# A change to a kernel

A Trainium2 kernel in raw Bass. Each change is traced through the code before it is run; then its result is given, and at the end why.

## The inputs

From the reference program:

~~~python
D_MODEL = 1024
BATCH = 1
SEQ = 512
DEPTH = 2
HEAD_DIM = 64
A_HEADS = 8
A_Q_RANK = 256
A_KV_RANK = 128
A_NOPE_DIM = 64
A_ROPE_DIM = 32
A_V_DIM = 64
B_HEADS = 8
B_BRANCHES = ((128, 1), (512, 4), (2048, 16))
C_HEADS = 16
GRID_W = 64
NA_ROWS = 8
NA_COLS = 16
NA_COL_BLOCK = 16
NA_BAND = NA_COL_BLOCK + NA_COLS
D_FF = -(-8 * D_MODEL // (3 * 256)) * 256
ROPE_THETA = 10000.0
EPS = 1e-6
Q_BLOCK = 128
NEG_INF = -1e30
N_EVEN = (DEPTH + 1) // 2
N_ODD = DEPTH // 2
EVEN_IN_COLS = A_Q_RANK + A_KV_RANK + A_ROPE_DIM + 3 * B_HEADS * HEAD_DIM
EVEN_OUT_ROWS = A_HEADS * A_V_DIM + B_HEADS * HEAD_DIM
ODD_WIDTH = C_HEADS * HEAD_DIM
kernel_name = "hybrid_mla_dilated_neighbourhood_encoder"
_drawn_inputs = setup_inputs
def setup_inputs(seed: int = 0) -> dict:
    key = jax.random.key(seed)
    ks = jax.random.split(key, 20)
    f32 = jnp.float32
    def w(k, shape, fan_in):
        return jax.random.normal(k, shape, f32) * fan_in ** -0.5
    def gain(k, shape):
        return 1.0 + 0.05 * jax.random.normal(k, shape, f32)
    return {
        "x": jax.random.normal(ks[0], (BATCH, SEQ, D_MODEL), f32),
        "ev_norm": gain(ks[1], (N_EVEN, D_MODEL)),
        "ev_w_in": w(ks[2], (N_EVEN, D_MODEL, EVEN_IN_COLS), D_MODEL),
        "ev_q_norm": gain(ks[3], (N_EVEN, A_Q_RANK)),
        "ev_w_q_up": w(ks[4], (N_EVEN, A_Q_RANK, A_HEADS * (A_NOPE_DIM + A_ROPE_DIM)), A_Q_RANK),
        "ev_kv_norm": gain(ks[5], (N_EVEN, A_KV_RANK)),
        "ev_w_kv_up": w(ks[6], (N_EVEN, A_KV_RANK, A_HEADS * (A_NOPE_DIM + A_V_DIM)), A_KV_RANK),
        "ev_w_out": w(ks[7], (N_EVEN, EVEN_OUT_ROWS, D_MODEL), EVEN_OUT_ROWS),
        "od_norm": gain(ks[8], (N_ODD, D_MODEL)),
        "od_w_qkv": w(ks[9], (N_ODD, D_MODEL, 3 * ODD_WIDTH), D_MODEL),
        "od_rpb": 0.02 * jax.random.normal(ks[10], (N_ODD, C_HEADS, 2 * NA_ROWS - 1, 2 * NA_COLS - 1), f32),
        "od_w_out": w(ks[11], (N_ODD, ODD_WIDTH, D_MODEL), ODD_WIDTH),
        "ffn_norm": gain(ks[12], (DEPTH, D_MODEL)),
        "ffn_w_gate": w(ks[13], (DEPTH, D_MODEL, D_FF), D_MODEL),
        "ffn_w_up": w(ks[14], (DEPTH, D_MODEL, D_FF), D_MODEL),
        "ffn_w_down": w(ks[15], (DEPTH, D_FF, D_MODEL), D_FF),
        "final_norm": gain(ks[16], (D_MODEL,)),
    }
def setup_inputs(seed=0):
    import zlib
    import numpy as np
    out = dict(_drawn_inputs(seed))
    spreads = {}
    factors = {'ev_norm': 4.368,
     'ev_q_norm': 8.0,
     'ev_kv_norm': 6.103,
     'od_norm': 4.986,
     'od_rpb': 21.808}
    for name, (base, spread) in spreads.items():
        noise = np.random.default_rng([zlib.crc32(name.encode()), seed]).standard_normal(out[name].shape)
        drawn = base * np.exp(spread * noise) if base else spread * noise
        out[name] = __import__('jax').numpy.asarray(drawn.astype(out[name].dtype))
    for name, factor in factors.items():
        out[name] = (out[name] * factor).astype(out[name].dtype)
    return out
~~~

## The kernel

This version passes the check below. Parts that the changes do not touch are left out, as marked.

~~~python
from contextlib import ExitStack
import concourse.bass as bass
from concourse import mybir
F32 = mybir.dt.float32
F32R = mybir.dt.float32r
ALU = mybir.AluOpType
ACT = mybir.ActivationFunctionType
AX = mybir.AxisListType.X
P = 128
S = 512
DM = 1024
KT = DM // P
HD = 64
NOPE, ROPE = 64, 32
QA = NOPE + ROPE
QR, KVR = 256, 128
DFF = 2816
FT = DFF // P
A_PAIRS = B_PAIRS = 4
C_PAIRS = 8
RING = 4
EPS = 1e-6
STREAM = {
# ... lines 24 to 34 left out
PER = {k: v[0] for k, v in STREAM.items()}
STEP_CHUNKS = {k: v[1] // v[2] for k, v in STREAM.items()}
STEP_TILES = {k: v[3] for k, v in STREAM.items()}
CHUNK0, TILE0 = {}, {}
_c = _t = 0
for _k, (_per, _n, _steps, _tiles) in STREAM.items():
    CHUNK0[_k], TILE0[_k] = _c, _t
# ... lines 42 to 45 left out
    if phase in ("d0", "d1"):
# ... lines 47 to 53 left out
WIDE_OFF = [128, 64, 0]
BAND = 256
WIDE = 384
def build(nc, xT, gains, consts, tabA, tabB, lnc, cmask, bias, streams, out):
    ctx = ExitStack()
    with ctx:
        def sb(name, shape, dt=F32):
            return ctx.enter_context(nc.sbuf_tensor(name, shape, dt))
        def sem(name):
            return ctx.enter_context(nc.semaphore(name))
# ... lines 64 to 71 left out
        cst = sb("cst", [P, 2, P])
        tabs = sb("tabs", [P, 10 * S])
        p = sb("p", [P, 4, S])
        rq = sb("rq", [P, S])
        rk = sb("rk", [P, S])
        sw = sb("sw", [P, S])
# ... lines 78 to 86 stand in the diff
        mean, root, rinv = small[:, 48:52], small[:, 52:56], small[:, 56:60]
# ... lines 88 to 99 left out
        o_hi = part(24 * S, 8 * S).rearrange("p (k s) -> p k s", k=8)
        o_lo = part(32 * S, 8 * S).rearrange("p (k s) -> p k s", k=8)
        h_hi = part(0, FT * S).rearrange("p (k s) -> p k s", k=FT)
        h_lo = part(FT * S, FT * S).rearrange("p (k s) -> p k s", k=FT)
# ... lines 104 to 106 left out
        wide = tabs[:, 0:2 * WIDE].rearrange("p (h w) -> p h w", h=2)
# ... lines 108 to 116 stand in the diff
        w_hi_ready, square_done, root_done, xn_hi_done, exp_done, pt_hi_done, vT_done, v_hi_done, o1_done, \
# ... lines 118 to 132 stand in the diff
        n_tiles = 0
# ... lines 134 to 139 stand in the diff
            if name == "kv":
                return [vT[:]]
# ... lines 142 to 148 left out
        SLOTS, SPAN = 8, 15
        NTILES = {"a": 8, "b": 8, "c": 4}
        GAP = {"a": 1, "b": 1, "c": 2}
        PAIR0 = {"a": 0, "b": A_PAIRS, "c": 8}
# ... lines 153 to 164 left out
        def tau(kind, pair):
# ... lines 166 to 178 stand in the diff
                if name == "a0":
                    for c in range(n):
                        if c >= RING:
                            sp.wait_ge(w_lo_ready, c - RING + 1)
                        sp.dma_start(w_raw[:, c % RING, 0:per * P], src[c]).then_inc(landed[c % RING], 16)
# ... lines 184 to 199 left out
        def _(pe):
            mm = nc.tensor.matmul
            def weight_tile(phase, c0, n, bank, rhs, first, final, cols=P):
                per = PER[phase]
                if n % per == 0:
                    pe.wait_ge(w_lo_ready, c0 + (n // per + 1))
                s, o = (n // per) % RING, (n % per) * P
                a, b = w_hi[:, s, o:o + cols], w_lo[:, s, o:o + cols]
                r_hi, r_lo = rhs
                dst = ps[0:cols, bank, :]
# ... lines 210 to 221 stand in the diff
                              start=True, stop=True)
                last.then_inc(rbc_done, 1)
            def xn(k):
                return xn_hi[:, k, :], xn_lo[:, k, :]
# ... lines 226 to 267 left out
            def outputs(kind, pair, u):
# ... lines 269 to 285 left out
                else:
                    q0 = (u % 2) * 2 * P
                    for kt in range(4):
# ... lines 289 to 291 left out
                        last = mm(o, v, pt_lo[:, qs], start=False, stop=(kt == 3))
                last.then_inc(pv_done, 1)
            def project(kind, pair, s):
                step = pair - PAIR0[kind]
                c0 = step * STEP_CHUNKS[kind] + CHUNK0[kind]
                later = not isinstance(pair, int) or pair > 0
                if kind == "a":
# ... lines 299 to 304 stand in the diff
                        if later:
# ... lines 306 to 308 left out
                    elif s == 4:
                        pe.wait_ge(rope_t_done, pair * 2 + 1)
                        weight_tile("a", c0, 4, PJ, cn(2), True, True)
                    elif s == 5:
                        pe.wait_ge(rope_t_done, pair * 2 + 2)
                        weight_tile("a", c0, 6, PJ + 1, cn(2), True, True)
# ... lines 315 to 320 stand in the diff
                        pe.wait_ge(staged, pair * 2)
                    if m == 16:
                        pe.wait_ge(v_lo_done, pair * 2)
# ... lines 324 to 335 left out
            def heads(before, kind, pair, after):
                for s in range(SLOTS):
                    if before:
                        work(before, pair - 1, s + SLOTS)
# ... lines 340 to 346 stand in the diff
                        project(kind, p0, s)
                heads(before, kind, p0, kind)
                with pe.Fori(p0 + 1, p0 + n - 1) as pair:
                    heads(kind, kind, pair, kind)
                heads(kind, kind, p0 + n - 1, after)
# ... lines 352 to 402 stand in the diff
        def _(act):
            def copy(out, in_, scale=1.0):
                return nc.scalar.activation(out, in_, ACT.Copy, scale=scale)
            def split(phase, step, k):
                per, w = PER[phase], PER[phase] * P
                c = step * STEP_CHUNKS[phase] + (CHUNK0[phase] + k)
                act.wait_ge(landed[k % RING], chunk_bytes(phase, step, k))
                if isinstance(step, int):
                    if c >= RING:
                        act.wait_ge(tile_used, USED[c - RING])
                else:
                    K = STEP_CHUNKS[phase]
                    j = k - RING
                    back = through(phase, j) if j >= 0 else through(phase, j + K) - STEP_TILES[phase]
                    act.wait_ge(tile_used, step * STEP_TILES[phase] + (TILE0[phase] + back))
                copy(w_hi[:, k % RING, 0:w], w_raw[:, k % RING, 0:w]).then_inc(w_hi_ready, 1)
# ... lines 419 to 438 stand in the diff
                    act.wait_ge(pt_done, tau(kind, pair) + (t + 1))
                    nc.scalar.activation(p[:, t % 4, :], ps[:, SC + t % 2, :], ACT.Exp, bias=mn[:, t:t + 1], scale=-1.0,
# ... lines 441 to 485 left out
            def project(kind, pair, s):
# ... lines 487 to 523 left out
                else:
                    if s == 7:
                        scores_used(4)
                        tiles(16)
                        copy(k_hi[:, 0, :], ps[:, PJ, :])
# ... lines 529 to 537 stand in the diff
                    exps(kind, pair, t)
# ... lines 539 to 549 left out
            def heads(before, kind, pair, after, ahead=None):
                for s in range(SLOTS):
# ... lines 552 to 562 left out
                    if ahead and s >= 4:
                        split(ahead, 0, s - 4)
            def pairs(kind, n, before, after, ahead=None):
# ... lines 566 to 572 stand in the diff
                    heads(kind, kind, pair, kind)
                heads(kind, kind, p0 + n - 1, after, ahead)
# ... lines 575 to 655 stand in the diff
            def low(out, full, high):
                return tt(out, full, high.bitcast(F32), sub)
            def split(phase, step, k):
# ... lines 659 to 673 stand in the diff
                    gk = gain[:, GAIN[name] + k:GAIN[name] + k + 1]
                    if name == "fin":
                        nc.vector.scalar_tensor_tensor(out=src, in0=src, scalar=gk, in1=ps[:, SC + 1, :], op0=mul,
                                                       op1=mul).then_inc(fin_done, 1)
                        continue
                    if g0 + k >= 4:
# ... lines 680 to 685 stand in the diff
                if kind == "a":
                    nc.vector.tensor_reduce(mn[:, t:t + 1], o, AX, ALU.min).then_inc(min_done, 1)
# ... lines 688 to 725 left out
            def project(kind, pair, s):
# ... lines 727 to 731 left out
                if kind == "a":
                    if s in (2, 3):
                        h, dst = s - 2, (rq, rk)[s - 2]
                        tiles(2 * (h + 1))
                        tt(dst[0:QA, :], ps[0:QA, PJ + h, :], tA[0:QA, 0, :], mul)
# ... lines 737 to 744 stand in the diff
                        low(q_lo[0:QA, h, :], (rq, rk)[h][0:QA, :], q_hi[0:QA, h, :])
# ... lines 746 to 752 left out
                if s in (7, 8):
# ... lines 754 to 758 left out
                    if kind == "b":
                        low(q_lo[r, h, :], rk[r, :], q_hi[r, h, :]).then_inc(staged, 1)
                    else:
# ... lines 762 to 770 stand in the diff
                    turned(kind, pair, t)
# ... lines 772 to 799 left out
            def pairs(kind, n, before, after, ahead=None):
# ... lines 801 to 807 stand in the diff
                    heads(kind, kind, pair, kind)
                heads(kind, kind, p0 + n - 1, after, ahead)
                if after is None:
                    for j in range(SLOTS, SPAN):
                        work(kind, p0 + n - 1, j)
            def pads():
                for t in (q_hi, q_lo):
# ... lines 815 to 839 stand in the diff
                    dve.wait_ge(silu_done, f + (layer * FT + 1 + CR_SILU))
                    dve.wait_ge(tile_used, f * 16 + (TILE0[phase] + 16))
                    if not isinstance(f, int) or f + layer > 0:
                        dve.wait_ge(hid_lo_done, f + layer * FT)
                    tt(rk[:], ps[:, 1, :], rq[:], mul).then_inc(hid_done, 1)
# ... lines 845 to 874 stand in the diff
            dve.wait_ge(kpe_done, 2)
            tt(of[r, :], to[r, :], of[r, :], add).then_inc(kpe_done, 1)
            dve.wait_ge(stage_hi_done, 1)
# ... lines 878 to 912 stand in the diff
                for k, (hi, lo) in enumerate(norm_dst(name)):
                    pool.wait_ge(xn_hi_done, g0 + k + 1)
                    tt(lo, p[:, (g0 + k) % 4, :], hi.bitcast(F32), sub).then_inc(xn_done, 1)
            def normalise(kind, pair, t):
                pool.wait_ge(rden_done, tau(kind, pair) + (t + 1))
# ... lines 918 to 921 left out
            def biases(pair, h):
                for kind in range(3):
                    last = tt(bt[:, h, kind, :], cm[:, kind, :], wide[:, h, WIDE_OFF[kind]:WIDE_OFF[kind] + BAND], sub)
                last.then_inc(bias_ready, 1)
# ... lines 926 to 931 stand in the diff
                    tt(sw[:], sw[:], tB[:, 2 * m + 1, :], mul).then_inc(rope_m_done, 1)
                    pool.wait_ge(rope_m_done, (pair - 4) * 2 + (m + 1))
                    pool.wait_ge(rope_t_done, pair * 2 + (m + 1))
                    dst = (rq, rk)[m][:]
                    tt(dst, dst, sw[:], add).then_inc(rope_done, 1)
                if kind == "c" and s == 0:
                    pool.wait_ge(bias_ready, (pair - 8) * 2)
                    load_biases(pair)
                if kind == "c" and s in (3, 7):
                    h = s // 4
                    pool.wait_ge(bias_landed, (pair - 7) * 16)
                    pool.wait_ge(min_done, tau(kind, pair) + (2 * h - 2))
                    biases(pair, h)
# ... lines 945 to 957 left out
            def out_low(kind, pair):
                pool.wait_ge(o_hi_done, pair + 1)
                k = pair - 8 if kind == "c" else pair
                dst, hi = o_lo[:, bass.ds(k, 1), :], o_hi[:, bass.ds(k, 1), :]
                tt(dst, of[:].rearrange("p (k s) -> p k s", k=1), hi.bitcast(F32), sub).then_inc(o_lo_done, 1)
            def pairs(kind, n, before, after):
                p0 = PAIR0[kind]
                if kind == "c":
                    pool.wait_ge(cmask_landed, 16)
# ... lines 967 to 972 stand in the diff
                heads(kind, kind, p0 + n - 1, after)
# ... lines 974 to 1019 stand in the diff
    if a.shape[1] < P:
        a = np.concatenate([a, np.zeros((a.shape[0], P - a.shape[1]), a.dtype)], axis=1)
    return [a[k * P:(k + 1) * P] for k in range(a.shape[0] // P)]
# ... lines 1023 to 1028 left out
def _layout(i):
    import numpy as np
    ar = np.arange
    nat = (ar(S) % 8) * 64 + ar(S) // 8
    w_in, q_up, kv_up = i["ev_w_in"][0], i["ev_w_q_up"][0], i["ev_w_kv_up"][0]
# ... lines 1034 to 1040 stand in the diff
            c = h * QA
# ... lines 1042 to 1049 left out
    t["c"] = sum([_rows(i["od_w_qkv"][0], m * DM + pr * P + ar(P)) for pr in range(8) for m in (1, 0, 2)], [])
# ... lines 1051 to 1056 stand in the diff
    for name, a in (("ev", i["ev_norm"][0]), ("f0", i["ffn_norm"][0]), ("od", i["od_norm"][0]),
# ... lines 1058 to 1085 left out
    for kind, j in enumerate((0, 1, 3)):
# ... lines 1087 to 1116 left out
~~~

## The check

Each version is built for the chip and then run in the instruction-level simulator with its race detector on. The run must end, and the outputs must be finite and agree with the reference within bounds. A version can fail by a data race, a semaphore race, a deadlock, NaN or inf, wrong values, a read of memory that it has not written, or a refusal by the build. The simulator fills memory that was never written with NaN and refuses most reads of bytes that still belong to an earlier tile.

## Change 1, to the kernel above

~~~diff
--- before.py
+++ after.py
@@ -78,9 +78,10 @@
         vT = sb("vT", [P, S])
         to = sb("to", [P, S])
         of = sb("of", [P, S])
-        acc = sb("acc", [P, S])
+        sq = sb("sq", [P, S])
         small = sb("small", [P, 64])
         ps = ctx.enter_context(nc.psum_tensor("ps", [P, 8, S], F32))
+        squares = [sw, sq]
         ident, ones = cst[:, 0, :], cst[:, 1, :]
         PJ, SC, PTB, OB = 0, 3, 5, 7
         mn, den, rden = small[:, 0:16], small[:, 16:32], small[:, 32:48]
@@ -108,9 +109,10 @@
         cm = tabs[:, 2 * WIDE:2 * WIDE + 3 * BAND].rearrange("p (k w) -> p k w", k=3)
         bt = tabs[:, 1536:1536 + 6 * BAND].rearrange("p (h k w) -> p h k w", h=2, k=3)
         landed = [sem(f"landed{s}") for s in range(RING)]
-        x_landed, gain_landed, cst_landed, tabA_landed, tabB_landed, lnc_landed, cmask_landed, bias_landed, \
+        x_landed = [sem(f"x_landed{h}") for h in range(4)]
+        gain_landed, cst_landed, tabA_landed, tabB_landed, lnc_landed, cmask_landed, bias_landed, \
             vsh_landed, vsh2_landed = [sem(n) for n in (
-                "x_landed gain_landed cst_landed tabA_landed tabB_landed lnc_landed cmask_landed bias_landed "
+                "gain_landed cst_landed tabA_landed tabB_landed lnc_landed cmask_landed bias_landed "
                 "vsh_landed vsh2_landed").split()]
         tile_used, ss_done, rbc_done, score_done, pt_done, vt_done, pv_done = [sem(n) for n in (
             "tile_used ss_done rbc_done score_done pt_done vt_done pv_done").split()]
@@ -118,15 +120,16 @@
             o_hi_done, c_done, swap_done, stage_hi_done, silu_done, hid_hi_done = [sem(n) for n in (
                 "w_hi_ready square_done root_done xn_hi_done exp_done pt_hi_done vT_done v_hi_done o1_done "
                 "o_hi_done c_done swap_done stage_hi_done silu_done hid_hi_done").split()]
-        w_lo_ready, mean_done, diag_done, rinv_done, xf_done, min_done, rden_done, pt_lo_done, v_lo_done, o2_done, \
+        w_lo_ready, square2_done, mean_done, diag_done, rinv_done, xf_done, min_done, rden_done, pt_lo_done, v_lo_done, o2_done, \
             rope_t_done, staged, kpe_done, pads_done, hid_done, res_done, fin_done, minima_go = [sem(n) for n in (
-                "w_lo_ready mean_done diag_done rinv_done xf_done min_done rden_done pt_lo_done v_lo_done o2_done "
+                "w_lo_ready square2_done mean_done diag_done rinv_done xf_done min_done rden_done pt_lo_done v_lo_done o2_done "
                 "rope_t_done staged kpe_done pads_done hid_done res_done fin_done minima_go").split()]
-        acc_zero, acc_done, xn_done, norm_done, rope_m_done, rope_done, o_lo_done, bias_ready, hid_lo_done = [
+        xn_done, norm_done, rope_m_done, rope_done, o_lo_done, bias_ready, hid_lo_done = [
             sem(n) for n in (
-                "acc_zero acc_done xn_done norm_done rope_m_done rope_done o_lo_done bias_ready hid_lo_done").split()]
+                "xn_done norm_done rope_m_done rope_done o_lo_done bias_ready hid_lo_done").split()]
         stored = sem("stored")
         CR_EXP, CR_PT, CR_PV, CR_PTL, CR_OLO, CR_SILU, CR_HID, CR_RES = 2, 4, 2, 2, 1, 1, 1, 2
+        SQUARES = {"eo": 7, "d0": 15, "oo": 23, "d1": 31}
         NORMS = ["ev", "q", "kv", "f0", "od", "f1", "fin"]
         WIDTH = {"ev": 8, "q": 2, "kv": 1, "f0": 8, "od": 8, "f1": 8, "fin": 8}
         END = {}
@@ -134,6 +137,8 @@
         for name in NORMS:
             n_tiles += WIDTH[name]
             END[name] = n_tiles
+        PROBS = {"eo": 8 * (A_PAIRS + B_PAIRS) + CR_PTL, "oo": 8 * (A_PAIRS + B_PAIRS) + 4 * C_PAIRS + CR_PTL}
+        PROBS["d0"], PROBS["d1"] = PROBS["eo"], PROBS["oo"]
         def norm_src(name):
             if name == "q":
                 return [rq[:], rk[:]]
@@ -166,13 +171,15 @@
             return pair * 4 + 32 if kind == "c" else pair * 8
         def outputs_ahead(kind, pair):
             return pair * 2 + 16 if kind == "c" else pair * 4
+        first_squares = [p[:, 0, :], rq, p[:, 1, :], rk, p[:, 2, :], vT, p[:, 3, :], to]
         block = ctx.enter_context(nc.Block())
         @block.sync
         def _(sp):
-            for h in range(2):
-                sp.dma_start(x[:, 4 * h:4 * h + 4, :], xT[:, 4 * h:4 * h + 4, :]).then_inc(x_landed, 16)
+            for h in range(4):
+                sp.dma_start(x[:, 2 * h:2 * h + 2, :], xT[:, 2 * h:2 * h + 2, :]).then_inc(x_landed[h], 16)
+                if h == 0:
+                    sp.dma_start(cst[:], consts).then_inc(cst_landed, 16)
             sp.dma_start(gain[:], gains).then_inc(gain_landed, 16)
-            sp.dma_start(cst[:], consts).then_inc(cst_landed, 16)
             for name in STREAM:
                 per, n = STREAM[name][0:2]
                 base, src = CHUNK0[name], streams[name]
@@ -210,12 +217,12 @@
                 mm(dst, a, r_hi, start=first, stop=False)
                 mm(dst, a, r_lo, start=False, stop=False)
                 mm(dst, b, r_hi, start=False, stop=final).then_inc(tile_used, 1)
+            def square_sum(src, first=False, final=False):
+                for t in range(4):
+                    last = mm(ps[:, SC, t:t + 1], src[:, t * P:(t + 1) * P], ones[:, 0:1], start=(first and t == 0),
+                              stop=(final and t == 3))
+                last.then_inc(ss_done, 1)
             def norm(n):
-                name = NORMS[n]
-                pe.wait_ge(acc_done, END[name])
-                for t in range(4):
-                    last = mm(ps[:, SC, t:t + 1], acc[:, t * P:(t + 1) * P], ones[:, 0:1], start=True, stop=True)
-                last.then_inc(ss_done, 1)
                 pe.wait_ge(diag_done, n + 1)
                 for t in range(4):
                     last = mm(ps[:, SC + 1, t * P:(t + 1) * P], ones, of[:, t * P:(t + 1) * P],
@@ -299,6 +306,8 @@
                     if s == 1:
                         if later:
                             pe.wait_ge(vT_done, pair)
+                        else:
+                            pe.wait_ge(xn_done, END["kv"])
                         for k in range(2):
                             weight_tile("a", c0, k, PJ, cn(k), k == 0, k == 1)
                     elif s == 2:
@@ -315,6 +324,8 @@
                     return
                 m0 = sum(FILL[kind][:s])
                 for m in range(m0, m0 + FILL[kind][s]):
+                    if m < KT and isinstance(pair, int) and pair == 8:
+                        pe.wait_ge(xn_done, END["f0"] + m + 1)
                     if m == 0 and isinstance(pair, int) and pair == A_PAIRS:
                         pe.wait_ge(vT_done, pair)
                     if m == 8:
@@ -340,7 +351,7 @@
                     work(kind, pair, s)
                     if after:
                         project(after, pair + 1, s)
-            def pairs(kind, n, before, after):
+            def pairs(kind, n, before, after, early=None):
                 p0 = PAIR0[kind]
                 if before is None:
                     for s in range(SLOTS):
@@ -352,51 +363,99 @@
                 if after is None:
                     for j in range(SLOTS, SPAN):
                         work(kind, p0 + n - 1, j)
-            def columns(phase, m0, nk, rhs):
-                with pe.Fori(0, 4) as i:
+                        for m in range(2):
+                            early(2 * (j - SLOTS) + m)
+            def columns(phase, m0, sq0, nk, rhs, step0):
+                half = PER[phase] * STEP_CHUNKS[phase] // 2
+                def tile(i, u):
+                    for k in range(nk):
+                        weight_tile(phase, i * STEP_CHUNKS[phase] + CHUNK0[phase], u * half + k, PTB + u, rhs(k),
+                                    k == 0, k == nk - 1)
+                def squares_of(m, u, first=False, final=False):
+                    pe.wait_ge(square_done, m + (sq0 + 1))
+                    square_sum(squares[u], first, final)
+                step0()
+                pe.wait_ge(pt_lo_done, PROBS[phase])
+                tile(1, 0)
+                squares_of(0, 0, first=True)
+                squares_of(1, 1)
+                tile(1, 1)
+                squares_of(2, 0)
+                with pe.Fori(2, 4) as i:
                     for u in range(2):
                         pe.wait_ge(res_done, i * 2 + (m0 + u + 1))
-                        for k in range(nk):
-                            n = u * PER[phase] * STEP_CHUNKS[phase] // 2 + k
-                            weight_tile(phase, i * STEP_CHUNKS[phase] + CHUNK0[phase], n, PTB + u, rhs(k), k == 0,
-                                        k == nk - 1)
+                        tile(i, u)
+                        squares_of(i * 2 + (u - 1), 1 - u)
+                squares_of(7, 1, final=True)
+            def heads_out(k):
+                return o_hi[:, k, :], o_lo[:, k, :]
+            def project_out(phase, pairs_done):
+                def early(m):
+                    if m == 0:
+                        pe.wait_ge(o_lo_done, pairs_done - 1 + CR_OLO)
+                    weight_tile(phase, CHUNK0[phase], m, PJ + m // 7, heads_out(m % 7), m % 7 == 0, False)
+                def late():
+                    pe.wait_ge(o_lo_done, pairs_done + CR_OLO)
+                    for u in range(2):
+                        weight_tile(phase, CHUNK0[phase], 14 + u, PJ + u, heads_out(7), False, True)
+                return early, late
+            def hidden_tile(k):
+                return h_hi[:, k, :], h_lo[:, k, :]
             def ffn(layer):
                 phase = f"u{layer}"
-                with pe.Fori(0, FT) as f:
+                down = f"d{layer}"
+                end = END["f0" if layer == 0 else "f1"]
+                for k in range(KT):
+                    pe.wait_ge(xn_done, end - KT + k + 1)
+                    for g in range(2):
+                        weight_tile(phase, CHUNK0[phase], 2 * k + g, g, xn(k), k == 0, k == KT - 1)
+                with pe.Fori(1, FT) as f:
                     for g in range(2):
                         free = (silu_done, CR_SILU) if g == 0 else (hid_done, CR_HID)
                         pe.wait_ge(free[0], f + (layer * FT + free[1]))
                         for k in range(KT):
                             weight_tile(phase, f * 4 + CHUNK0[phase], g * KT + k, g, xn(k), k == 0, k == KT - 1)
-                pe.wait_ge(hid_lo_done, (layer + 1) * FT)
-                columns(f"d{layer}", 8 + 16 * layer, FT, lambda k: (h_hi[:, k, :], h_lo[:, k, :]))
+                def step0():
+                    pe.wait_ge(hid_lo_done, (layer + 1) * FT - 1)
+                    for u, bank in enumerate((PJ + 2, OB)):
+                        for k in range(FT):
+                            if u == 0 and k == FT - 1:
+                                pe.wait_ge(hid_lo_done, (layer + 1) * FT)
+                            weight_tile(down, CHUNK0[down], u * 24 + k, bank, hidden_tile(k), k == 0, k == FT - 1)
+                columns(down, 8 + 16 * layer, SQUARES[down], FT, hidden_tile, step0)
             pe.sem_inc(pt_done, CR_PT)
             pe.sem_inc(pv_done, CR_PV)
             pe.wait_ge(cst_landed, 16)
+            for k in range(KT):
+                pe.wait_ge((square_done, square2_done)[k % 2], k // 2 + 1)
+                square_sum(first_squares[k], k == 0, k == KT - 1)
             norm(0)
-            for m in range(4):
-                for k in range(KT):
-                    if m == 0:
-                        pe.wait_ge(xn_done, k + 1)
-                    weight_tile("a0", 0, m * KT + k, (PJ, PJ + 1, PJ + 2, OB)[m], xn(k), k == 0, k == KT - 1,
-                                cols=P if m < 3 else 2 * ROPE)
+            for k in range(KT):
+                pe.wait_ge(xn_done, k + 1)
+                for m in range(2):
+                    weight_tile("a0", 0, 2 * k + m, PJ + m, xn(k), k == 0, k == KT - 1)
+            for k in range(KT):
+                weight_tile("a0", 0, 16 + k, OB, xn(k), k == 0, k == KT - 1, cols=2 * ROPE)
+            for m in range(2):
+                pe.wait_ge(square_done, 5 + m)
+                square_sum(squares[m], m == 0, m == 1)
+            for k in range(KT):
+                weight_tile("a0", 0, 24 + k, PJ + 2, xn(k), k == 0, k == KT - 1)
             norm(1)
+            pe.wait_ge(square_done, 7)
+            square_sum(squares[0], True, True)
             norm(2)
-            pe.wait_ge(xn_done, END["kv"])
             pairs("a", A_PAIRS, None, "b")
-            pairs("b", B_PAIRS, "a", None)
-            pe.wait_ge(o_lo_done, 8 + CR_OLO)
-            columns("eo", 0, KT, lambda k: (o_hi[:, k, :], o_lo[:, k, :]))
+            early, late = project_out("eo", 8)
+            pairs("b", B_PAIRS, "a", None, early)
+            columns("eo", 0, SQUARES["eo"], KT, heads_out, late)
             norm(3)
-            pe.wait_ge(xn_done, END["f0"])
             ffn(0)
             norm(4)
-            pe.wait_ge(xn_done, END["od"])
-            pairs("c", C_PAIRS, None, None)
-            pe.wait_ge(o_lo_done, 16 + CR_OLO)
-            columns("oo", 16, KT, lambda k: (o_hi[:, k, :], o_lo[:, k, :]))
+            early, late = project_out("oo", 16)
+            pairs("c", C_PAIRS, None, None, early)
+            columns("oo", 16, SQUARES["oo"], KT, heads_out, late)
             norm(5)
-            pe.wait_ge(xn_done, END["f1"])
             ffn(1)
             norm(6)
         @block.scalar
@@ -419,20 +478,19 @@
             def chunk_bytes(phase, step, k):
                 K = STEP_CHUNKS[phase]
                 return step * (16 * K // RING) + 16 * ((CHUNK0[phase] + k) // RING + 1)
-            def square(src, n):
-                if n >= 1:
-                    act.wait_ge(acc_done, n)
-                nc.scalar.activation(sw[:], src, ACT.Square).then_inc(square_done, 1)
-            def norm(n):
-                name = NORMS[n]
+            def take_root(n):
                 act.wait_ge(mean_done, n + 1)
                 nc.scalar.activation(root, mean, ACT.Sqrt).then_inc(root_done, 1)
-                if name == "fin":
-                    return
+            def highs(n):
+                name = NORMS[n]
                 g0 = END[name] - WIDTH[name]
                 for k, (hi, lo) in enumerate(norm_dst(name)):
                     act.wait_ge(xf_done, g0 + k + 1)
                     copy(hi, p[:, (g0 + k) % 4, :]).then_inc(xn_hi_done, 1)
+            def norm(n, ahead):
+                take_root(n)
+                split(ahead, 0, 3)
+                highs(n)
             def exps(kind, pair, t):
                 act.wait_ge(min_done, tau(kind, pair) + (t + 1))
                 if kind == "a":
@@ -529,9 +587,10 @@
                         copy(q_hi[0:HD, 0, :], ps[0:HD, PJ + 1, :], -HD ** -0.5).then_inc(stage_hi_done, 1)
                     if s == 8:
                         copy(q_hi[HD:P, 1, :], ps[HD:P, PJ + 1, :], -HD ** -0.5).then_inc(stage_hi_done, 1)
-            def splits(kind, pair, s):
+            def splits(kind, pair, s, done=0):
                 for k in SPLITS[kind].get(s, ()):
-                    split(kind, pair - PAIR0[kind], k)
+                    if k >= done:
+                        split(kind, pair - PAIR0[kind], k)
             def work(kind, pair, j):
                 t = tile_at(kind, j, 1)
                 if t is not None:
@@ -566,7 +625,7 @@
                 p0 = PAIR0[kind]
                 if before is None:
                     for s in range(SLOTS):
-                        splits(kind, p0, s)
+                        splits(kind, p0, s, RING)
                         project(kind, p0, s)
                 heads(before, kind, p0, kind)
                 with act.Fori(p0 + 1, p0 + n - 1) as pair:
@@ -575,81 +634,98 @@
                 if after is None:
                     for j in range(SLOTS, SPAN):
                         work(kind, p0 + n - 1, j)
-            def columns(phase, m0, sq0):
+            def columns(phase, m0, sums, ahead):
                 K = STEP_CHUNKS[phase]
                 done = RING if phase in ("eo", "oo") else 0
-                def step(i, before):
+                def square(m, u):
+                    act.wait_ge(res_done, m + (m0 + 1 + CR_RES))
+                    act.wait_ge(ss_done, m + (sums - 1))
+                    nc.scalar.activation(squares[u][:].rearrange("p (k s) -> p k s", k=1), x[:, bass.ds(m, 1), :],
+                                         ACT.Square).then_inc(square_done, 1)
+                def step(i):
                     for k in range(K):
-                        if before or k >= done:
-                            split(phase, i, k)
-                        if k == 1 and before:
-                            added(i * 2 - 1)
+                        split(phase, i, k)
+                        if k == 1:
+                            if isinstance(i, int):
+                                square(0, 0)
+                            square(i * 2 - 1, 1)
                         if k == K // 2 + 1:
-                            added(i * 2)
-                def added(m):
-                    act.wait_ge(res_done, m + (m0 + 1 + CR_RES))
-                    act.wait_ge(acc_done, m + sq0)
-                    nc.scalar.activation(sw[:].rearrange("p (k s) -> p k s", k=1), x[:, bass.ds(m, 1), :],
-                                         ACT.Square).then_inc(square_done, 1)
-                step(0, False)
-                with act.Fori(1, 4) as i:
-                    step(i, True)
-                added(7)
+                            square(i * 2, 0)
+                for k in range(done, K):
+                    split(phase, 0, k)
+                step(1)
+                with act.Fori(2, 4) as i:
+                    step(i)
+                nc.scalar.preload_act_table(ACT.Sqrt)
+                if ahead:
+                    for k in range(3):
+                        split(ahead, 0, k)
+                square(7, 1)
             def ffn(layer):
                 phase = f"u{layer}"
                 def silu(f):
-                    act.wait_ge(tile_used, f * 16 + (TILE0[phase] + 8))
+                    ready = 15 if isinstance(f, int) else 8
+                    act.wait_ge(tile_used, f * 16 + (TILE0[phase] + ready))
                     act.wait_ge(hid_done, f + (layer * FT + CR_HID))
                     nc.scalar.activation(rq[:], ps[:, 0, :], ACT.Silu).then_inc(silu_done, 1)
                 def hidden(f):
                     act.wait_ge(hid_done, f + (layer * FT + 1 + CR_HID))
                     copy(h_hi[:, bass.ds(f, 1), :], rk[:].rearrange("p (k s) -> p k s", k=1)).then_inc(hid_hi_done, 1)
-                def step(f, before):
+                def step(f):
                     split(phase, f, 0)
                     split(phase, f, 1)
-                    if before:
-                        hidden(f - 1)
+                    hidden(f - 1)
                     split(phase, f, 2)
                     split(phase, f, 3)
                     silu(f)
-                step(0, False)
+                silu(0)
                 with act.Fori(1, FT) as f:
-                    step(f, True)
+                    step(f)
                 hidden(FT - 1)
-                columns(f"d{layer}", 8 + 16 * layer, END["f0" if layer == 0 else "f1"])
+                columns(f"d{layer}", 8 + 16 * layer, END["f0" if layer == 0 else "f1"], "c" if layer == 0 else None)
             act.sem_inc(exp_done, CR_EXP)
             act.sem_inc(silu_done, CR_SILU)
-            for k in range(KT):
-                act.wait_ge(x_landed, 32)
-                square(x[:, k, :], k)
-            split("a0", 0, 0)
-            split("a0", 0, 1)
-            split("a0", 0, 2)
-            norm(0)
-            for k in range(3, 8):
+            for k in range(0, KT, 2):
+                act.wait_ge(x_landed[k // 2], 16)
+                nc.scalar.activation(first_squares[k], x[:, k, :], ACT.Square).then_inc(square_done, 1)
+            nc.scalar.preload_act_table(ACT.Sqrt)
+            for k in range(3):
                 split("a0", 0, k)
-                if k in (5, 6, 7):
-                    m = k - 5
-                    act.wait_ge(tile_used, 8 * (m + 1))
-                    square(ps[:, PJ + m, :], 8 + m)
-                    copy((rq, rk, vT)[m][:], ps[:, PJ + m, :]).then_inc(c_done, 1)
+            norm(0, "a0")
+            for k in range(4, 7):
+                split("a0", 0, k)
+            act.wait_ge(tile_used, 16)
+            for m in range(2):
+                nc.scalar.activation(squares[m][:], ps[:, PJ + m, :], ACT.Square).then_inc(square_done, 1)
+                copy((rq, rk)[m][:], ps[:, PJ + m, :]).then_inc(c_done, 1)
+            split("a0", 0, 7)
             act.wait_ge(kpe_done, 3)
             for h in range(2):
                 last = copy(k_hi[NOPE:QA, h, :], of[NOPE:QA, :])
             last.then_inc(stage_hi_done, 1)
-            norm(1)
-            norm(2)
+            take_root(1)
+            split("a", 0, 0)
+            act.wait_ge(tile_used, 32)
+            act.wait_ge(ss_done, END["q"])
+            nc.scalar.activation(sw[:], ps[:, PJ + 2, :], ACT.Square).then_inc(square_done, 1)
+            copy(vT[:], ps[:, PJ + 2, :]).then_inc(c_done, 1)
+            split("a", 0, 1)
+            highs(1)
+            take_root(2)
+            split("a", 0, 2)
+            split("a", 0, 3)
+            highs(2)
             pairs("a", A_PAIRS, None, "b")
             pairs("b", B_PAIRS, "a", None, "eo")
-            columns("eo", 0, END["kv"])
-            norm(3)
+            columns("eo", 0, END["kv"], "u0")
+            norm(3, "u0")
             ffn(0)
-            norm(4)
+            norm(4, "c")
             pairs("c", C_PAIRS, None, None, "oo")
-            columns("oo", 16, END["od"])
-            norm(5)
+            columns("oo", 16, END["od"], "u1")
+            norm(5, "u1")
             ffn(1)
-            norm(6)
+            take_root(6)
         @block.vector
         def _(dve):
             tt, sub, mul, add = nc.vector.tensor_tensor, ALU.subtract, ALU.mult, ALU.add
@@ -659,15 +735,17 @@
                 w = PER[phase] * P
                 dve.wait_ge(w_hi_ready, step * STEP_CHUNKS[phase] + (CHUNK0[phase] + k + 1))
                 low(w_lo[:, k % RING, 0:w], w_raw[:, k % RING, 0:w], w_hi[:, k % RING, 0:w]).then_inc(w_lo_ready, 1)
-            def norm(n):
+            def inverse_rms(n):
                 name = NORMS[n]
-                dve.wait_ge(ss_done, n + 1)
+                dve.wait_ge(ss_done, END[name])
                 nc.vector.tensor_scalar(mean, ps[:, SC, 0:4], 1.0 / (WIDTH[name] * P), EPS, mul, add).then_inc(mean_done, 1)
                 dve.wait_ge(root_done, n + 1)
                 nc.vector.reciprocal(rinv, root).then_inc(rinv_done, 1)
                 dve.wait_ge(rinv_done, n + 1)
                 tt(of[:].rearrange("p (t s) -> p t s", t=4), ident.unsqueeze(1).to_broadcast([P, 4, P]),
                    rinv.unsqueeze(2).to_broadcast([P, 4, P]), mul).then_inc(diag_done, 1)
+            def normed(n):
+                name = NORMS[n]
                 dve.wait_ge(rbc_done, n + 1)
                 g0 = END[name] - WIDTH[name]
                 for k, src in enumerate(norm_src(name)):
@@ -680,6 +758,11 @@
                         dve.wait_ge(xn_done, g0 + k - 3)
                     nc.vector.scalar_tensor_tensor(out=p[:, (g0 + k) % 4, :], in0=src, scalar=gk, in1=ps[:, SC + 1, :],
                                                    op0=mul, op1=mul).then_inc(xf_done, 1)
+            def norm(n, ahead):
+                inverse_rms(n)
+                if ahead:
+                    split(ahead, 0, 3)
+                normed(n)
             def minima(kind, pair, t):
                 dve.wait_ge(score_done, tau(kind, pair) + (t + 1))
                 o = ps[:, SC + t % 2, :]
@@ -737,8 +820,6 @@
                         if h == 1:
                             dve.wait_ge(rope_done, pair * 2 + 1)
                         tt(sw[NOPE:QA, :], ps[QA:P, PJ + h, :], tA[NOPE:QA, 1, :], mul).then_inc(rope_t_done, 1)
-                        dve.wait_ge(rope_t_done, pair * 2 + (h + 1))
-                        tt(dst[NOPE:QA, :], dst[NOPE:QA, :], sw[NOPE:QA, :], add).then_inc(rope_done, 1)
                     if s in (6, 8):
                         h = 0 if s == 6 else 1
                         stage_hi(h)
@@ -762,9 +843,10 @@
                         nc.vector.scalar_tensor_tensor(out=q_lo[r, h, :], in0=ps[r, PJ + 1, :], scalar=-HD ** -0.5,
                                                        in1=q_hi[r, h, :].bitcast(F32), op0=mul, op1=sub
                                                        ).then_inc(staged, 1)
-            def splits(kind, pair, s):
+            def splits(kind, pair, s, done=0):
                 for k in SPLITS[kind].get(s, ()):
-                    split(kind, pair - PAIR0[kind], k)
+                    if k >= done:
+                        split(kind, pair - PAIR0[kind], k)
             def work(kind, pair, j):
                 t = tile_at(kind, j, 4)
                 if t is not None:
@@ -801,7 +883,7 @@
                 p0 = PAIR0[kind]
                 if before is None:
                     for s in range(SLOTS):
-                        splits(kind, p0, s)
+                        splits(kind, p0, s, RING)
                         project(kind, p0, s)
                 heads(before, kind, p0, kind)
                 with dve.Fori(p0 + 1, p0 + n - 1) as pair:
@@ -815,25 +897,34 @@
                     nc.vector.memset(t[HD:P, 0, :].bitcast(F32), 0.0)
                     last = nc.vector.memset(t[0:HD, 1, :].bitcast(F32), 0.0)
                 last.then_inc(pads_done, 1)
-            def columns(phase, nk):
+            def columns(phase, nk, banks, ahead):
                 K = STEP_CHUNKS[phase]
                 done = RING if phase in ("eo", "oo") else 0
-                def added(m, u):
+                def added(m, bank):
                     dve.wait_ge(tile_used, m * nk + (TILE0[phase] + nk))
                     xm = x[:, bass.ds(m, 1), :]
-                    tt(xm, ps[:, PTB + u, :].rearrange("p (k s) -> p k s", k=1), xm, add).then_inc(res_done, 1)
-                def step(i, before):
+                    tt(xm, ps[:, bank, :].rearrange("p (k s) -> p k s", k=1), xm, add).then_inc(res_done, 1)
+                def step(i):
                     for k in range(K):
-                        if before or k >= done:
-                            split(phase, i, k)
-                        if k == 1 and before:
-                            added(i * 2 - 1, 1)
+                        split(phase, i, k)
+                        if k == 1:
+                            if isinstance(i, int):
+                                dve.wait_ge(tile_used, 2 * nk + TILE0[phase])
+                                added(0, banks[0])
+                                added(1, banks[1])
+                            else:
+                                added(i * 2 - 1, PTB + 1)
                         if k == K // 2 + 1:
-                            added(i * 2, 0)
-                step(0, False)
-                with dve.Fori(1, 4) as i:
-                    step(i, True)
-                added(7, 1)
+                            added(i * 2, PTB)
+                for k in range(done, K):
+                    split(phase, 0, k)
+                step(1)
+                with dve.Fori(2, 4) as i:
+                    step(i)
+                if ahead:
+                    for k in range(3):
+                        split(ahead, 0, k)
+                added(7, PTB + 1)
             def ffn(layer):
                 phase = f"u{layer}"
                 def hidden(f):
@@ -845,30 +936,29 @@
                 def step(f, before):
                     split(phase, f, 0)
                     split(phase, f, 1)
-                    if before == "first":
-                        hidden(0)
-                    elif before:
-                        hidden(f - 1)
+                    hidden(before)
                     split(phase, f, 2)
                     split(phase, f, 3)
-                step(0, False)
-                step(1, "first")
+                step(1, 0)
                 with dve.Fori(2, FT) as f:
-                    step(f, True)
+                    step(f, f - 1)
                 hidden(FT - 1)
-                columns(f"d{layer}", FT)
+                columns(f"d{layer}", FT, (PJ + 2, OB), "c" if layer == 0 else None)
             dve.sem_inc(pt_lo_done, CR_PTL)
             dve.sem_inc(hid_done, CR_HID)
             dve.sem_inc(res_done, CR_RES)
+            for k in range(1, KT, 2):
+                dve.wait_ge(x_landed[k // 2], 16)
+                tt(first_squares[k][:], x[:, k, :], x[:, k, :], mul).then_inc(square2_done, 1)
             for k in range(3):
                 split("a0", 0, k)
             dve.wait_ge(gain_landed, 16)
             dve.wait_ge(cst_landed, 16)
-            norm(0)
-            for k in range(3, 8):
+            norm(0, "a0")
+            for k in range(4, 8):
                 split("a0", 0, k)
             dve.wait_ge(tabA_landed, 16)
-            dve.wait_ge(tile_used, 32)
+            dve.wait_ge(tile_used, 24)
             r = slice(NOPE, QA)
             tt(to[r, :], ps[0:ROPE, OB, :], tA[0:ROPE, 1, :], mul).then_inc(kpe_done, 1)
             tt(of[r, :], ps[ROPE:2 * ROPE, OB, :], tA[QA:P, 0, :], mul).then_inc(kpe_done, 1)
@@ -878,35 +968,34 @@
             for h in range(2):
                 last = low(k_lo[r, h, :], of[r, :], k_hi[r, h, :])
             last.then_inc(o2_done, 1)
+            inverse_rms(1)
+            split("a", 0, 0)
+            split("a", 0, 1)
+            dve.wait_ge(c_done, 2)
+            normed(1)
+            inverse_rms(2)
+            split("a", 0, 2)
+            split("a", 0, 3)
             dve.wait_ge(c_done, 3)
-            norm(1)
-            norm(2)
+            normed(2)
+            nc.vector.memset(sw[:], 0.0)
             dve.wait_ge(tabB_landed, 16)
             dve.wait_ge(lnc_landed, 16)
             pairs("a", A_PAIRS, None, "b")
             pairs("b", B_PAIRS, "a", None, "eo")
-            columns("eo", KT)
-            norm(3)
+            columns("eo", KT, (PJ, PJ + 1), "u0")
+            norm(3, "u0")
             ffn(0)
-            norm(4)
             pads()
+            norm(4, "c")
             pairs("c", C_PAIRS, None, None, "oo")
-            columns("oo", KT)
-            norm(5)
+            columns("oo", KT, (PJ, PJ + 1), "u1")
+            norm(5, "u1")
             ffn(1)
-            norm(6)
+            norm(6, None)
         @block.gpsimd
         def _(pool):
             tt, sub, mul, add = nc.gpsimd.tensor_tensor, ALU.subtract, ALU.mult, ALU.add
-            def square_add(n):
-                pool.wait_ge(square_done, n + 1)
-                if not isinstance(n, int) or n >= 1:
-                    pool.wait_ge(acc_done, n)
-                tt(acc[:], acc[:], sw[:], add).then_inc(acc_done, 1)
-            def clear(n):
-                pool.wait_ge(ss_done, n + 1)
-                nc.gpsimd.memset(acc[:], 0.0).then_inc(acc_zero, 1)
-                pool.wait_ge(acc_zero, n + 2)
             def norm_low(n):
                 name = NORMS[n]
                 g0 = END[name] - WIDTH[name]
@@ -926,6 +1015,11 @@
             def load_biases(pair):
                 pool.dma_start(wide, bias[bass.ds((pair - 8) * 2, 2)].rearrange("h p w -> p h w")).then_inc(bias_landed, 16)
             def project(kind, pair, s):
+                if kind == "a" and s in (2, 3):
+                    h = s - 2
+                    pool.wait_ge(rope_t_done, pair * 2 + (h + 1))
+                    dst = (rq, rk)[h][:]
+                    tt(dst, dst, sw[:], add).then_inc(rope_done, 1)
                 if kind == "b" and s in (4, 6):
                     m = 0 if s == 4 else 1
                     pool.wait_ge(swap_done, (pair - 4) * 2 + (m + 1))
@@ -967,6 +1061,9 @@
                     pool.wait_ge(bias_landed, 16)
                     biases(p0, 0)
                     biases(p0, 1)
+                elif before is None:
+                    for s in range(SLOTS):
+                        project(kind, p0, s)
                 heads(before, kind, p0, kind)
                 with pool.Fori(p0 + 1, p0 + n - 1) as pair:
                     heads(kind, kind, pair, kind)
@@ -974,46 +1071,26 @@
                 if after is None:
                     for j in range(SLOTS, SPAN):
                         work(kind, p0 + n - 1, j)
-            def columns(sq0):
-                with pool.Fori(0, 8) as m:
-                    square_add(m + sq0)
             def ffn(layer):
                 with pool.Fori(0, FT) as f:
                     pool.wait_ge(hid_hi_done, f + (layer * FT + 1))
                     tt(h_lo[:, bass.ds(f, 1), :], rk[:].rearrange("p (k s) -> p k s", k=1),
                        h_hi[:, bass.ds(f, 1), :].bitcast(F32), sub).then_inc(hid_lo_done, 1)
-                columns(END["f0" if layer == 0 else "f1"])
             pool.sem_inc(o_lo_done, CR_OLO)
-            nc.gpsimd.memset(acc[:], 0.0).then_inc(acc_zero, 1)
-            pool.wait_ge(acc_zero, 1)
-            for k in range(KT):
-                square_add(k)
-            clear(0)
             norm_low(0)
-            square_add(8)
-            square_add(9)
-            clear(1)
-            square_add(10)
             norm_low(1)
-            clear(2)
             norm_low(2)
             pool.wait_ge(tabB_landed, 16)
             pairs("a", A_PAIRS, None, "b")
             pairs("b", B_PAIRS, "a", None)
-            columns(END["kv"])
-            clear(3)
             norm_low(3)
             pool.dma_start(cm, cmask).then_inc(cmask_landed, 16)
             load_biases(8)
             ffn(0)
-            clear(4)
             norm_low(4)
             pairs("c", C_PAIRS, None, None)
-            columns(END["od"])
-            clear(5)
             norm_low(5)
             ffn(1)
-            clear(6)
 def _rows(w, cols):
     import numpy as np
     a = np.ascontiguousarray(w[:, cols]) if not isinstance(cols, slice) else w[:, cols]
@@ -1034,7 +1111,8 @@
     swap = np.r_[16:32, 0:16]
     t = {}
     kpe = QR + KVR + ar(ROPE)
-    t["a0"] = sum([_rows(w_in, ar(m * P, m * P + P)) for m in range(3)], []) + _rows(w_in, np.r_[kpe, kpe[swap]])
+    q0, q1, kv = (_rows(w_in, ar(m * P, m * P + P)) for m in range(3))
+    t["a0"] = sum([[q0[k], q1[k]] for k in range(KT)], []) + _rows(w_in, np.r_[kpe, kpe[swap]]) + kv
     t["a"], t["b"] = [], []
     for pr in range(A_PAIRS):
         for h in (2 * pr, 2 * pr + 1):
@@ -1051,6 +1129,9 @@
     for l in range(2):
         t[f"u{l}"] = sum([_rows(i[w][l], f * P + ar(P)) for f in range(FT) for w in ("ffn_w_gate", "ffn_w_up")], [])
         t[f"d{l}"] = sum([_rows(i["ffn_w_down"][l], m * P + ar(P)) + [None, None] for m in range(8)], [])
+        t[f"u{l}"][:16] = sum([[t[f"u{l}"][k], t[f"u{l}"][KT + k]] for k in range(KT)], [])
+    for name in ("eo", "oo"):
+        t[name][:16] = t[name][:7] + t[name][8:15] + [t[name][7], t[name][15]]
     arrays = {f"w_{k}": _chunks(v, PER[k]) for k, v in t.items()}
     arrays["xT"] = np.ascontiguousarray(i["x"][0][nat].T.reshape(KT, P, S).transpose(1, 0, 2))
     g = np.zeros((P, 48), np.float32)
~~~

### Trace

Step 1. The hunks in order.
- Buffers: `acc` becomes `sq`, and `squares = [sw, sq]`.
- Semaphores: four `x_landed`, new `square2_done`; `acc_zero` and `acc_done` go. New tables `SQUARES` and `PROBS`.
- Sync: x arrives in four DMAs, with consts after the first.
- PE: `square_sum` accumulates squares in bank SC=3. Projection-out starts early in banks 0 and 1; d-phase step 0 goes to banks 2 and 7. u tile 0 and a0 are reordered, and some xn waits are per k.
- ACT: squares alternate two buffers, splits run ahead, Sqrt tables are preloaded.
- DVE: odd first squares, split norm, `memset(sw)`, rope add removed, `pads()` moved.
- Pool: rope add for kind a over all partitions; square adds removed.
- Host: a0, u and eo/oo tile orders.

Step 2. Do the square counts agree? ACT makes 4 first squares on `square_done`, then 2 for q and 1 for kv: 7. `SQUARES` is 7, 15, 23, 31, eight per columns phase. `ss_done` gets 8, 10, 11, then 19, 27, 35, 43, equal to `END`. The removed `acc_done` and `acc_zero` waits have no printed user left. These counts match.

Step 3. Do the first squares read landed data? Tile k waits `x_landed[k // 2]`, one semaphore per DMA, threshold 16. PE waits `k // 2 + 1` on the semaphore for its parity: k=6 needs `square_done` 4, k=7 needs `square2_done` 4. The targets p, rq, rk, vT, `to` are rewritten only after mean or rbc of norm 0, which need all eight sums.

Step 4. Is accumulation in bank 3 sound? Only `first and t == 0` starts. The Trainium skill's PSUM page says first_mm clears the bits of the whole bank, so t=1..3 overwrite and later sums add. No second start occurs inside a group. q's sums begin after PE saw `diag_done` 1, so DVE has read the old mean. kv's sum follows norm(1), hence `diag_done` 2. Good.

Step 5. The a0 order. PE uses tiles 0..15 as q0/q1 pairs, 16..23 kpe, 24..31 kv; the host list is `[q0[k], q1[k]]`, kpe, kv. ACT waits 16 before reading banks 0 and 1, DVE waits 24 for bank 7, ACT waits 32 for bank 2. ACT performs split 7 after the q squares; PE needs it only at tile 28. ACT's kv square into `sw` waits `ss_done` 10, so the q sum has read it. `highs(1)` follows `tile_used` 32. ACT and DVE both take splits in order a0 0..7, then a 0..3. No circular wait appears.

Step 6. norm(1)/norm(2) interplay. DVE's `of` is rewritten for norm 1 after `stage_hi_done` 1, and for norm 2 after `rbc_done` 2. `normed(1)` waits `c_done` 2, `normed(2)` waits 3. DVE's `memset(sw)` follows `ss_done` 11, so PE has finished reading `sw`.

Step 7. The pool rope add covers 128 partitions. Are all bytes written? `sw` is zero outside rows 64:96, and rq/rk rows 96:128 hold ACT's full copies. Rows 0:64 gain zero. Pool waits `rope_t_done, pair * 2 + (h + 1)`, raised by DVE's later sw write. For h=1 DVE waits `rope_done, pair * 2 + 1` before rewriting sw. For h=0 of the next pair no direct wait is printed; however DVE's q_lo for h=1 (s=8) follows `stage_hi(h)`, whose ACT copy of rk needs the rope result. ACT's own wait is in omitted lines; the old code needed `rope_done` there too. Pool's first pair runs through the new `elif before is None`. b's count continues at 8.

Step 8. Early output projection. Slots j=8..14 issue m=0..13 in banks 0 and 1, head m%7. m=0 waits `o_lo_done` 8: credit 1 plus pairs 0..6. `late` waits 9 and adds head 7 as tiles 14, 15. The host makes `t[:7] + t[8:15] + [t[7], t[15]]`, matching. Are banks 0 and 1 free? No projection runs with `after is None`, and the last pair's scores depend on staged q and k, evacuated from them. The transpose bank for v is omitted; the wait `v_lo_done` at m==16 sits with the third projection bank, not 0 or 1. The four weight chunks were split at s=4..7.

Step 9. Columns by hand, eo. `pt_lo_done` 66 = 64+2 frees banks 3..6; oo needs 98 = 64+32+2. DVE step 1 waits 16 tiles, then adds 0 and 1 from banks 0 and 1. PE tile(1,0) to bank 5, sums 0 and 1, tile(1,1) to bank 6, sum 2. ACT square m waits `ss_done` m+10: m=2 needs 12, the sum of m=0 in the same buffer. For i=2,u=0 PE waits `res_done` 5, that is 2+3 adds, m=2, the bank's previous user. i=2,u=1 needs m=3, added at k==1. i=3 sums 5 and 6, then 7. Balanced.

Step 10. Could splits ahead deadlock at the tail? DVE takes u0 chunks 0..2 before `added(7)`; ACT releases them on tiles of tile(3,0) and, for chunk 2, inside tile(3,1). That tile needs only the add of m=5, already issued in step 3. PE's sums 5 and 6 depend on earlier squares. ACT then does `square(7, 1)`. It unwinds.

Step 11. d0 step 0 uses banks 2 and 7. It waits `hid_lo_done` 21, then 22 before k=21. ACT emits `hidden(FT - 1)` before the d0 splits, so the last one arrives. DVE waits 44 tiles before both adds. For K=16, if so, half=24 matches the tile offset 24.

Step 12. u tile 0: gate's last tile is n=14, so 15 used; `ready = 15`. The host interleave matches 2k+g. Credits for f=0 are already met, and both banks were consumed before the norm. DVE `hidden(0)` waits 16. Both engines take splits (1,0), (1,1), then hidden(0).

Step 13. Moved `pads()`: it follows DVE's `added(7, ...)`, which waits every d0 tile, so even if q_hi shares bytes with h_hi/h_lo, PE has finished. c projection for pair 8 waits `END["f0"] + m + 1`, 20..27, for its eight k.

Step 14. `preload_act_table(ACT.Sqrt)` precedes only Copy and Square. The ScalarE page says cheap functions such as copy are in every set, and the back end loads a set where needed. The call's legality cannot be read here. The stream sizes and `SPLITS`, which decide that four "a" chunks exist per step, are also omitted.

Step 15. No fault was found. The riskiest new access is Pool's read of `sw` against DVE's rewrite in the next pair, closed by `stage_hi(h)` before q_lo and, within a pair, by `dve.wait_ge(rope_done, pair * 2 + 1)`. The early use of banks 0 and 1 comes next. The forecast is that the version will pass, with residual risk in omitted lines.

Verdict before the run: it passes the check (chance of passing: 80 in 100).

### Result

The version failed with a data race.

~~~text
RaceCondition: Single-core race (core 0)
WRITE(sw) without proper synchronization with prior op WRITE(sw) which is DVE instruction #42, but this WRITE is only synchronized with DVE instructions through #41.
Prior Instruction I-6381 : DVE Memset out=[dt.float32@sw_set:[[512, 128], [1, 512]]] mode=Const constant=0 
Current Instruction I-6386 : DVE TensorTensor out=[dt.float32@sw_set+32768:[[512, 32], [1, 512]]] in=[dt.float32@ps_set+393216:[[4096, 32], [1, 512]], dt.float32@tabs_set+328192:[[5120, 32], [1, 512]]] op=AluOpType.mult  update:S[rope_t_done]++1
~~~

## Trying a fix

The prior write is I-6381, DVE #42: the change's `nc.vector.memset(sw[:], 0.0)`, with no `then_inc`. The current write, I-6386, is DVE's `tt(sw[NOPE:QA, :], ...)` for pair 0, h=0: offset 32768 is 64*512, row `NOPE`; the PSUM offset 393216 is 96*4096, row `QA`, bank 0. Its rows 64:96 overlap the memset. Only h=1 waits for `rope_done`, and the other waits between them count table DMAs or PE work, so the order reaches only #41. Queue order completes nothing. A repair can make DVE wait for the memset's completion. A semaphore of its own, waited on straight after the memset, shifts no existing count. The later `rope_t_done` increment also carries that order to Pool's full-height read. The later `sw` rewrites of kind a have `rope_done` or staging waits; the latter rest partly on omitted lines.

~~~diff
--- before.py
+++ after.py
@@ -129,4 +129,5 @@
                 "xn_done norm_done rope_m_done rope_done o_lo_done bias_ready hid_lo_done").split()]
         stored = sem("stored")
+        sw_zero = sem("sw_zero")
         CR_EXP, CR_PT, CR_PV, CR_PTL, CR_OLO, CR_SILU, CR_HID, CR_RES = 2, 4, 2, 2, 1, 1, 1, 2
         SQUARES = {"eo": 7, "d0": 15, "oo": 23, "d1": 31}
@@ -979,5 +980,6 @@
             dve.wait_ge(c_done, 3)
             normed(2)
-            nc.vector.memset(sw[:], 0.0)
+            nc.vector.memset(sw[:], 0.0).then_inc(sw_zero, 1)
+            dve.wait_ge(sw_zero, 1)
             dve.wait_ge(tabB_landed, 16)
             dve.wait_ge(lnc_landed, 16)
~~~

The memset now raises `sw_zero` and DVE waits for it before any rope product, so both the partial rewrite and Pool's read follow the zeros. The semaphore has one increment and one wait outside any loop, so it cannot deadlock or disturb another count. The remaining risk is a second fault behind the first: the message came early, before Pool's rope adds in the loop, the early projection and the columns phases. Some of their waits are omitted, which keeps the chance moderate. Chance of passing: 72 in 100.

The patched version passed the check.

The run confirms that the missing completion was the fault and that nothing hid behind it; the patched version was not run on a chip. The patch cures it and keeps the change. DVE stops just after the memset; the wait could stand just before `pairs("a", ...)`, after two waits for tables. That the waits between the writes "count table DMAs or PE work" is partly a guess: lines 727 to 731 and `SPLITS` are omitted.

## Why change 1 failed

Two overlapping writes on DVE need a wait or an explicit drain, between them, that cannot pass before the first one has completed, directly or through another engine; program order is not enough. That program order is not enough comes from the message. Before the change there was no memset, and DVE added only rows `NOPE:QA` of `sw`, after `dve.wait_ge(rope_t_done, pair * 2 + (h + 1))`.

Whether a chip is harmed is unclear. The Trainium skill's VectorE page measures same-engine stale reads and says one intervening DVE op removes them; `tt(dst[0:QA, :], ...)` stands between these two writes.

The trace in hindsight. The forecast before the first run was wrong, and step 6 is where it went wrong. It looked only backwards from the memset: "DVE's `memset(sw)` follows `ss_done` 11, so PE has finished reading `sw`." Nothing was checked forwards.

Step 7 then took "`sw` is zero outside rows 64:96" as settled and asked about Pool's read and the later reuse of `sw`, not about the order of the memset and the first DVE product. Step 15 ranked that reuse highest and closed it with `stage_hi(h)` across pairs and `rope_done` within a pair. Neither orders the first rewrite after the memset.

The printed code showed the gap: the line `nc.vector.memset(sw[:], 0.0)` has no `then_inc`. Elsewhere the kernel waits on its own engine, for example `dve.wait_ge(rinv_done, n + 1)` straight after the reciprocal. The Trainium skill's VectorE page also warns that the DRAIN does not make a same-engine read-after-write safe. The recounted semaphore totals in steps 2, 9 and 11 hold.

To carry over. When a change to a raw kernel adds an initializing write such as a memset, check that every later overlapping write or read, on the same engine too, follows a wait (or, on the same engine, an explicit drain) that its completion must precede. The increment may be its own or that of a later compute instruction of its engine, as `last.then_inc(pads_done, 1)` is for all the memsets of `pads()`.
